# A change to a kernel

A Trainium2 kernel in raw Bass. Each change is traced through the code before it is run; then its result is given, and at the end why.

## The inputs

From the reference program:

~~~python
D_MODEL = 1024
BATCH = 1
SEQ = 256
DEPTH = 2
HEAD_DIM = 64
CONV_CH = 512
CONV_K = 3
FOX_HEADS = 8
FOX_WIDTH = FOX_HEADS * HEAD_DIM
EVEN_IN = 3 * CONV_CH + 3 * FOX_WIDTH + FOX_HEADS
Q_BLOCK = 128
NSA_GROUPS = 4
NSA_HPG = 4
NSA_HEADS = NSA_GROUPS * NSA_HPG
NSA_WIDTH = NSA_HEADS * HEAD_DIM
NSA_KV = NSA_GROUPS * HEAD_DIM
CMP_LEN = 32
CMP_STRIDE = 16
SLC_LEN = 64
SLC_TOPN = 16
WINDOW = 512
SLC_QCHUNK = 16
ODD_IN = NSA_WIDTH + 6 * NSA_KV + 3 * NSA_HEADS
REL_BUCKETS = 32
REL_MAX_DIST = 128
PEER_HEADS = 8
PEER_NKEYS = 128
PEER_EXPERTS = PEER_NKEYS * PEER_NKEYS
PEER_QDIM = 128
PEER_TOPK = 16
PEER_CHUNK = 128
N_EVEN = (DEPTH + 1) // 2
N_ODD = DEPTH // 2
EPS = 1e-6
NEG_INF = -1e30
FORCE_SCORE = 1e6
N_HEADS = D_MODEL // HEAD_DIM
SWA_Q_HEADS = N_HEADS // 2
SWA_KV_HEADS = max(1, SWA_Q_HEADS // 4)
MOBA_HEADS = N_HEADS - SWA_Q_HEADS
SWA_WIDTH = SWA_Q_HEADS * HEAD_DIM
SWA_KV_WIDTH = SWA_KV_HEADS * HEAD_DIM
MOBA_WIDTH = MOBA_HEADS * HEAD_DIM
def setup_inputs(seed=0):
    out = dict(first_inputs(seed))
    for name, value in second_inputs(seed + 1).items():
        if name != "x":
            out[name + "_2"] = value
    return out
def setup_inputs(seed=0):
    import zlib
    import numpy as np
    out = dict(_drawn_inputs(seed))
    spreads = {}
    factors = {'ada_b': 3.166,
     'even_q_g': 8.0,
     'even_k_g': 8.0,
     'odd_b_gate': 48.79,
     'odd_q_g': 8.0,
     'odd_k_g': 8.0,
     'odd_cmp_pos': 4.393,
     'ada_b_2': 2.764,
     'mix_b_in_2': 5.7,
     'attn_sinks_2': 4.736,
     'group_gain_2': 8.207,
     'rel_table': 4.234}
    for name, (base, spread) in spreads.items():
        noise = np.random.default_rng([zlib.crc32(name.encode()), seed]).standard_normal(out[name].shape)
        drawn = base * np.exp(spread * noise) if base else spread * noise
        out[name] = jnp.asarray(drawn.astype(out[name].dtype))
    for name, factor in factors.items():
        out[name] = (out[name] * factor).astype(out[name].dtype)
    return out
~~~

## The kernel

This version passes the check below. Parts that the changes do not touch are left out, as marked.

~~~python
import math
from contextlib import ExitStack
import numpy as np
import concourse.bass as bass
from concourse import mybir
F32 = mybir.dt.float32
F32R = mybir.dt.float32r
U32 = mybir.dt.uint32
ALU = mybir.AluOpType
ACT = mybir.ActivationFunctionType
AX = mybir.AxisListType
P = 128
S = 256
TT = S // P
D = 1024
KD = D // P
# ... lines 17 to 24 left out
FF = 2816
NF = FF // P
NE = 128
# ... lines 28 to 46 left out
NVEC = 30
# ... lines 48 to 71 left out
FFN_UNITS = 3 * NF
HYB_UNITS = 2 + 16 + 8
HYB_SPLIT = 12 + 8
PHASES = ["mix0", "peer0", "mix1", "peer1", "ffn0", "hyb0", "ffn1", "ffn2", "hyb1", "ffn3"]
_SIZE = {"mix0": MIX0_UNITS, "mix1": MIX1_UNITS, "peer": PEER_UNITS, "ffn": FFN_UNITS, "hyb": HYB_UNITS}
def phase_units(name):
    return _SIZE[name] if name in _SIZE else _SIZE[name[:-1]]
def program(nc, xT, par, tab, vrow, cond, ada, stream, out):
# ... lines 80 to 82 left out
    for ph in phases:
# ... lines 84 to 90 left out
    for ph in PHASES:
        split0[ph] = nsplit
        nsplit += {"p": 2 * NE - NPLAIN, "f": 3 * NF, "h": HYB_SPLIT, "m": 0}[ph[0]]
    xhi0, xlo0 = {}, {}
    xhis = xlos = 0
    for ph in PHASES:
# ... lines 97 to 99 left out
    norm_no = {"mix0": 0, "peer0": 1, "mix1": 2, "peer1": 3}
    k = 4
    for ph in PHASES[4:]:
        norm_no[ph] = k
        k += 2
    with ExitStack() as ctx:
        place = {}
        def sb(name, shape, dt=F32):
            place[name] = -(-nc.sbuf_base // 32) * 32
            return ctx.enter_context(nc.sbuf_tensor(name, shape, dt))
        def over(name, other, shape, at=0, dt=F32R):
            return nc.alloc_sbuf_tensor_at(name, shape, dt, offset=place[other] + 4 * at)
        def sem(name):
# ... lines 113 to 118 stand in the diff
        hT = sb("hT", [P, KD, S])
        ring = sb("ring", [P, SLOTS, UNIT])
        mods = sb("mods", [P, NVEC, KD])
        prm = sb("prm", [P, NPAR])
# ... lines 123 to 129 stand in the diff
        pick = sb("pick", [P, 7, NE])
        flat = arena[:].rearrange("p a b -> p (a b)")
# ... lines 132 to 137 left out
        def pc(name, i=0, n=None):
            a, w = COL[name]
            return prm[:, a + i:a + i + (w - i if n is None else n)]
        ident, ones, bd, iota = pc("ident"), pc("ones"), pc("bd"), pc("iota")
        eps = small[:, 0:1]
        sq = cut(KD * S).rearrange("p (a b) -> p a b", a=KD)
# ... lines 144 to 160 left out
        assert og_at % 8 == 0 and late_at % 8 == 0 and late_at >= og_at + 2 * KD * S and late_at >= sum_at + 2 * NF * S
# ... lines 162 to 175 left out
        rows = cut(4).rearrange("p (a b) -> p a b", a=2)
# ... lines 177 to 200 left out
        ada_start = cut(FIRST * D).rearrange("p (a n) -> p a n", a=FIRST)
        assert used[0] <= ffn_at
        adaw = score[:].rearrange("p a g n -> p (a g n)").rearrange("p (a n) -> p a n", a=SLOTS)
        cond_late = hT[:].rearrange("p a b -> p (a b)")[:, 0:D]
        used[0] = end_at
        cond_ffn = cut(D)
        ada_ffn = cut(SLOTS * D).rearrange("p (a n) -> p a n", a=SLOTS)
        used[0] = sum_at
        hparts = over("hidden_parts", "arena", [P, 2, NF, S], sum_at)
        cut(2 * NF * S)
# ... lines 211 to 213 left out
        r_si = sb("r_si", [P, 16, TOPK], U32)
        r_sif = pick[:, 2:4, :].rearrange("p a b -> p (a b)").rearrange("p (g k) -> p g k", g=16)
        r_cv = pick[:, 4, :].rearrange("p (g k) -> p g k", g=PH)
        r_ci = sb("r_ci", [P, PH, TOPK], U32)
        r_ab = sb("r_ab", [P, 2, NE], U32)
        r_abf = pick[:, 5:7, :]
        r_out = sb("r_out", [P, TT, 3, NE])
        r_outT = sb("r_outT", [P, 3, S])
# ... lines 222 to 243 left out
        ysb = flat[:, NE * S - TT * D:].rearrange("p (t n) -> p t n", t=TT)
        pq = stat
        xt = x[:].rearrange("p a b -> p (a b)").rearrange("p (t d) -> p t d", t=TT)
# ... lines 247 to 253 stand in the diff
        o_root, o_inv = tok[:, 20:24], tok[:, 24:28]
        passed = sem("passed")
# ... lines 256 to 321 left out
        og_sum = sem("og_sum")
        og_std = sem("og_std")
# ... lines 324 to 331 stand in the diff
        y_rooted = sem("y_rooted")
        x_squared = sem("x_squared")
        x_halved = sem("x_halved")
# ... lines 335 to 375 left out
            return PHASES.index(ph) >= 4
        def row_no(ph):
            return PHASES.index(ph) - 3
        def row_of(ph):
            return arow[:, 1 if ph.startswith("hyb") else 0, :]
        def piece_of(a, k):
            return a[:, k // 2, k % 2 * 512:(k % 2 + 1) * 512]
        def hx(kt):
            return ps[4 + kt // 2][:, kt % 2 * S:(kt % 2 + 1) * S]
        def next_hyb(ph):
            i = PHASES.index(ph) + 1
            return PHASES[i] if i < len(PHASES) and PHASES[i].startswith("hyb") else None
# ... lines 388 to 416 left out
        def parts_of(unit, n):
            if n in (split0["ffn0"] - 2, split0["ffn0"] - 1):
                return late[:, n % 2, :], low_of(unit)
            if n in (split0["ffn1"] + 2, split0["ffn2"] + 2, split0["ffn3"] + 2):
                return spare[:], low_of(unit)
            extra = late if n >= split0["ffn0"] else early
            four = n >= split0["ffn0"] or any(0 <= n - split0[ph] < DIRECT - NPLAIN for ph in ("peer0", "peer1"))
# ... lines 424 to 431 left out
        def _(sp):
            sp.dma_start(cond_early, cond[0:1, 0:D].to_broadcast([P, D])).then_inc(c_in, 16)
# ... lines 434 to 469 left out
        def _(pe):
# ... lines 471 to 490 left out
            def products_first(banks, unit, n, x_from, h_from):
# ... lines 492 to 505 left out
                for e, (out, (hi, lo)) in enumerate(zip(banks, parts)):
# ... lines 507 to 511 left out
            def products_t(bank, unit, n=P, it=0, per=0, brow=None):
                w = slot_of(unit)
                wait_unit(pe, unit, it, per)
                for tt in range(TT):
# ... lines 516 to 519 left out
                    if brow is not None:
                        mm = pe.matmul(out, ones[0:1, :], brow, start=False, stop=True)
                mm.then_inc(unit_done, 1)
            def busy(k, bank=ps[3]):
                for _ in range(k):
                    pe.matmul(bank[:, 0:P], ones, ones, start=True, stop=True)
            def sum_two(no, q):
                pe.wait_ge(sq_ready, 4 * no + q + 1)
                for kt in (2 * q, 2 * q + 1):
                    mm = pe.matmul(ps[0][:, 0:S], ones, sq[:, kt, :], start=(kt == 0), stop=(kt == KD - 1))
                if q == 3:
                    mm.then_inc(ss_ready, 1)
# ... lines 532 to 543 stand in the diff
                    for kt in range(KD):
                        mm = pe.matmul(hx(kt)[:, tt * P:(tt + 1) * P], xt[:, tt, kt * P:(kt + 1) * P], stat[:, tt, 0:P],
                                       start=True, stop=True)
# ... lines 547 to 550 left out
            def finish(unit, n, banks, lhs):
                parts = [parts_of(unit + e, n + e) for e in range(2)]
                for tt in range(TT):
                    toks = slice(tt * P, (tt + 1) * P)
                    for b in range(2):
                        cols = slice(b * 512, (b + 1) * 512)
                        for e, (hi, lo) in enumerate(parts):
# ... lines 558 to 567 left out
            def scores(g, k, inst):
# ... lines 569 to 575 left out
                else:
                    row = inst.get("row")
                    for tt in range(TT):
                        out = bank[:, 0:P] if tt == 0 else bank[:, P:TW]
                        n = P * (tt + 1)
                        mm = pe.matmul(out, inst["q"][h, tt * P:(tt + 1) * P], inst["k"][h, 0:n],
                                       start=True, stop=row is None)
                        if row is not None:
                            mm = pe.matmul(out, ones[0:1, :], row(n), start=False, stop=True)
# ... lines 585 to 618 left out
            def spread(unit, n, f):
                hi, lo = parts_of(unit, n)
                pe.wait_ge(wlo_ready, n + 1)
                for tt in range(TT):
                    toks = slice(tt * P, (tt + 1) * P)
                    for c, (part, w) in enumerate(((0, hi), (0, lo), (1, hi))):
                        for b in range(2):
                            mm = pe.matmul(ps[4 + 2 * tt + b][:, :], hparts[:, part, f, toks], w[:, b * 512:(b + 1) * 512],
                                           start=f == 0 and c == 0, stop=False)
                mm.then_inc(unit_done, 1)
# ... lines 629 to 643 left out
            def mix0(u):
# ... lines 645 to 675 left out
                insts = [dict(half=f, kind="full", q=qs_all[:, r], k=ks[:, r], begins=True, ends=True, last=f == 1,
                              v=[v_sb[:, 2 * r + b, f * HD:f * HD + HD] for b in range(2)],
                              row=lambda n, hd=2 * r + f: cumrow[0:1, hd, 0:n]) for r in range(4) for f in range(2)]
# ... lines 679 to 861 left out
            def hyb(ph, l, u):
# ... lines 863 to 917 left out
                for grp in range(2):
                    for tt in range(TT):
                        for kt in range(4):
                            mm = pe.matmul(ps[3][:, 2 * grp + tt:2 * grp + tt + 1], sq[:, 4 * grp + kt, tt * P:(tt + 1) * P],
                                           ones[:, 0:1], start=(kt == 0), stop=(kt == 3))
# ... lines 923 to 930 left out
            def ffn(ph, no, u):
                n = split0[ph]
                def column(c, it):
                    pe.wait_ge(ffn_h, it * 4 + (NF * no + c + 1))
# ... lines 935 to 937 left out
                pe.wait_ge(ffn_h, NF * no + 2)
                products_first([ps[w][:, 0:S] for w in range(3)], u, n, xlo0[ph], KD * norm_no_h[ph])
                products_split(ps[3][:, 0:S], u + 3, n + 3, xparts[:, 0], xparts[:, 1])
                with pe.Fori(0, NF // 4) as i:
# ... lines 942 to 959 stand in the diff
                keys = pc("keys", l * NE, NE)
                def query(hd):
# ... lines 962 to 1013 left out
                for k in range(DIRECT, DIRECT + BEFORE):
                    if k == DIRECT + 2:
                        for tt in range(TT):
                            pe.wait_ge(route_ready, TT * l + tt + 1)
                            for w, out in enumerate((ps[4][:, 0:S], route_j, route_g)):
                                mm = pe.transpose(out[:, tt * P:(tt + 1) * P], r_out[:, tt, w, :], ident)
# ... lines 1020 to 1034 left out
                ends = 8 if l else 4
                with pe.Fori(0, (NE - ends) // 4 - 1) as i:
                    for k in range(4, 8):
# ... lines 1038 to 1048 stand in the diff
                                                      x[:, kt, tt * P:(tt + 1) * P], ident)
                            mm.then_inc(x_turned, 1)
# ... lines 1051 to 1060 left out
                for b in range(2):
                    pe.wait_ge(y_act, b + 1)
                    pe.wait_ge(y_dve, b + 1)
                    for k in range(4 * b, 4 * b + 4):
                        for tt in range(TT):
                            c0 = (k % 2) * S + tt * P
                            mm = pe.transpose(ps[k // 2][:, c0:c0 + P], ysb[:, tt, k * P:(k + 1) * P], ident)
# ... lines 1068 to 1070 left out
            for ph in phases:
                if late_phase(ph):
                    turn_x(PHASES.index(ph) - 4, ps[0] if phases[phases.index(ph) - 1].startswith("hyb") else ps[3])
                elif ph != "peer1":
                    sum_squares(norm_no[ph])
                if ph != "mix0" and not late_phase(ph):
                    busy(13, ps[4])
                if ph == "mix0":
                    pe.wait_ge(tab_ready, 1)
                    for a, name in enumerate(("rel", "rel2")):
# ... lines 1081 to 1088 left out
                elif ph == "mix1":
                    mix1(u)
                elif ph.startswith("peer"):
                    peer(ph, int(ph[-1]), u)
                elif ph.startswith("ffn"):
                    ffn(ph, int(ph[-1]), u)
                else:
                    hyb(ph, int(ph[-1]), u)
        @block.scalar
        def _(act):
            def high(unit, n, it=0, per=0):
                hi, _ = parts_of(unit, n)
                wait_unit(act, unit, it, per)
                nc.scalar.copy(hi, raw_of(unit)).then_inc(whi_ready, 1)
            def have(func):
                act.drain()
                nc.scalar.activation(small[:, 30:31], eps, func)
            def norm_in(no, ph):
                i = phases.index(ph)
                have(ACT.Sqrt)
                for q in range(4):
                    if i:
                        act.wait_ge(x_ready, KD * (i - 1) + 2 * q + 2)
                    nc.scalar.activation(sq[:, 2 * q:2 * q + 2, :], x[:, 2 * q:2 * q + 2, :], ACT.Square).then_inc(sq_ready, 1)
                act.wait_ge(ss_ready, no + 1)
                nc.scalar.activation(stat[:, 0], ps[0][:, 0:S], ACT.Sqrt, bias=eps, scale=1.0 / D).then_inc(std_ready, 1)
                if ph.startswith("peer"):
                    have(ACT.Gelu_apprx_tanh)
            def shift(ph, vec):
                n = norm_no_h[ph]
                for kt in range(KD):
                    act.wait_ge(mid_ready, KD * n + kt + 1)
                    nc.scalar.activation(hT[:, kt, :], hT[:, kt, :], ACT.Identity, bias=mods[:, vec, kt:kt + 1]).then_inc(h_ready, 1)
            def turned_in(ph):
                no = PHASES.index(ph) - 4
                for kt in range(KD):
                    act.wait_ge(hx_ready, 4 * no + kt // 2 + 1)
                    out = xparts[:, 0, kt, :] if ph.startswith("ffn") else hT[:, kt, :]
                    nc.scalar.activation(out, hx(kt), ACT.Identity, bias=mods[:, vec_of(ph), kt:kt + 1],
# ... lines 1128 to 1138 stand in the diff
            def x_rooted_of(ph, tt):
                no = PHASES.index(ph) - 3
                act.drain()
                act.wait_ge(x_halved, TT * no + tt + 1)
                nc.scalar.activation(x_root[:, tt:tt + 1], x_sum[:, 2 * tt + 1:2 * tt + 2], ACT.Sqrt,
                                     bias=x_half[:, tt:tt + 1], scale=1.0 / D).then_inc(x_rooted, 1)
            def norm_out(ph, unit_last):
                no = PHASES.index(ph) - 4
                more = ph != phases[-1]
                def y_square(k):
                    if ph.startswith("hyb"):
                        act.wait_ge(y_mixed, 4 * int(ph[-1]) + k + 1)
                        y = piece_of(yt, k)
                    else:
                        if k < 3:
                            act.wait_ge(y_bank, 3 * row_no(ph) + k + 1)
# ... lines 1155 to 1158 left out
                def y_rooted_of(tt):
                    act.drain()
                    act.wait_ge(y_halved, TT * no + tt + 1)
                    nc.scalar.activation(y_root[:, tt:tt + 1], y_sum[:, 2 * tt + 1:2 * tt + 2], ACT.Sqrt,
                                         bias=y_half[:, tt:tt + 1], scale=1.0 / D).then_inc(y_rooted, 1)
# ... lines 1164 to 1182 left out
            def head_norm(c, bank, n=S, b=0, sums=ps[3]):
                nc.scalar.activation(hsq[:, 0:n], bank[:, 0:n], ACT.Square).then_inc(hn_sq, 1)
                act.wait_ge(hn_ss, c + 1)
                nc.scalar.activation(hstd[:, b, 0:n], sums[:, 0:n], ACT.Sqrt, bias=eps, scale=1.0 / HD).then_inc(hn_std, 1)
# ... lines 1187 to 1213 left out
            def mix0(u):
# ... lines 1215 to 1235 left out
                def conv(r):
# ... lines 1237 to 1239 left out
                    nc.scalar.copy(ccs, ps[(3 * r) % 2][:, 0:S]).then_inc(conv_c, 1)
# ... lines 1241 to 1251 left out
            def mix1(u):
# ... lines 1253 to 1282 left out
                def filled(j):
                    if j < 4:
                        wait_used(act, u + j)
                        nc.scalar.copy(kcv[:, j, :], ps[2 + j % 2][:, 0:S]).then_inc(kv_raw, 1)
# ... lines 1287 to 1303 left out
                    elif j == 16:
                        act.wait_ge(cmp_mm, 2)
                        nc.scalar.copy(vc_sb[0:NCMP, :, :], ps[3][0:NCMP, 0:2 * P].rearrange("p (a b) -> p a b", a=2)).then_inc(cmp_vc, 1)
                    elif j in (23, 27):
# ... lines 1308 to 1311 left out
                        nc.scalar.activation(sq[:, 2 * p:2 * p + 2, :], raw, ACT.Square).then_inc(hn_sq, 1)
# ... lines 1313 to 1327 left out
            def hyb(ph, l, u):
                n = split0[ph]
                act.drain()
                for q in range(4):
                    nc.scalar.copy(xparts[:, 0, 2 * q:2 * q + 2, :], hT[:, 2 * q:2 * q + 2, :]).then_inc(xhi_ready, 1)
# ... lines 1333 to 1335 left out
                nc.scalar.copy(v_sb[:, 2:4, :], ps[2][:, 0:S].rearrange("p (a b) -> p a b", a=2)).then_inc(v_ready, 1)
                wait_used(act, u + 2)
                nc.scalar.copy(v_sb[:, 0:2, :], ps[0][:, 0:S].rearrange("p (a b) -> p a b", a=2)).then_inc(v_ready, 1)
# ... lines 1339 to 1343 left out
                def gained(r):
# ... lines 1345 to 1347 left out
                    nc.scalar.activation(sq[:, chunk, :], oT[:, chunk, :], ACT.Square).then_inc(osq_ready, 1)
                for i in range(4):
# ... lines 1350 to 1362 left out
                    if i < 3:
                        wait_used(act, b + 3)
                        e = 4 * ((i + 1) % 2)
                        nc.scalar.copy(v_sb[:, e:e + 2, :], ps[0][:, 0:S].rearrange("p (a b) -> p a b", a=2)).then_inc(v_ready, 1)
# ... lines 1367 to 1376 left out
                have(ACT.Sqrt)
# ... lines 1378 to 1382 left out
                nc.scalar.activation(o_root, ps[3][:, 0:4], ACT.Sqrt, bias=eps, scale=1.0 / 512).then_inc(og_std, 1)
# ... lines 1384 to 1390 left out
            def ffn(ph, no, u):
# ... lines 1392 to 1395 left out
                def column(c, it=0, per=0, seen=0):
# ... lines 1397 to 1404 left out
                    act.wait_ge(ffn_h, seen + (NF * no + c + 3))
                    nc.scalar.copy(hparts[:, 0, seen + c, :], hid[:, c % 2, :]).then_inc(hhi_ready, 1)
                with act.Fori(0, NF // 4) as i:
                    for c in range(4):
                        column(c, i, 8, i * 4)
                for c in range(NF - 2, NF):
                    column(c)
                u, n = u + 2 * NF, n + 2 * NF
                with act.Fori(0, 2) as i:
                    for e in range(8):
                        wait_used(act, u + e, i, 8)
                        high(u + e + 3, n + e + 3, i, 8)
# ... lines 1417 to 1427 stand in the diff
                    if hd >= 2:
                        act.wait_ge(ps_ready, PH * l + hd - 1)
                    nc.scalar.copy(pq[:, hd % 2, :], ps[hd % 2][:, 0:S]).then_inc(pq_ready, 1)
                    act.wait_ge(ps_ready, PH * l + hd + 1)
                    for half in range(2):
                        c = nc.scalar.copy(score[:, :, 2 * hd + half, :],
# ... lines 1434 to 1438 left out
                for q in range(4):
                    nc.scalar.copy(xhi[:, 2 * q:2 * q + 2, :], hT[:, 2 * q:2 * q + 2, :]).then_inc(xhi_ready, 1)
# ... lines 1441 to 1458 left out
                for j in range(DIRECT):
                    gelu(j)
                    if j in EXP_AFTER:
# ... lines 1462 to 1464 left out
                        have(ACT.Gelu_apprx_tanh)
# ... lines 1466 to 1476 left out
                def activations_high(j, slot):
                    nc.scalar.copy(ahi[:, slot, :], arena[:, j, :]).then_inc(ahi_ready, 1)
# ... lines 1479 to 1502 left out
                        high(u + e + 2, n + e + 2, i, 4)
                for k in range(NE - ends, NE - 2):
# ... lines 1505 to 1512 stand in the diff
                            have(ACT.Sqrt)
                        e = k - NE + 6
                        c = nc.scalar.copy(piece_of(xt, e), ps[e][:, :])
# ... lines 1516 to 1531 left out
                for b in range(2):
                    nc.scalar.copy(ysb[:, 0, b * 512:(b + 1) * 512], ps[4 + b][:]).then_inc(y_act, 1)
# ... lines 1534 to 1537 left out
            for ph in phases:
                if late_phase(ph):
                    turned_in(ph)
                else:
                    norm_in(norm_no[ph], ph)
                    if ph == "mix0":
                        act.wait_ge(ada_read, 2)
                    shift(ph, vec_of(ph))
# ... lines 1546 to 1548 left out
                elif ph == "mix1":
                    mix1(u)
                elif ph.startswith("peer"):
                    peer(ph, int(ph[-1]), u)
                elif ph.startswith("ffn"):
                    ffn(ph, int(ph[-1]), u)
                else:
                    hyb(ph, int(ph[-1]), u)
# ... lines 1557 to 1560 left out
        def _(dve):
# ... lines 1562 to 1566 left out
            def norm_low(ph, xl, xh, freed=None):
                for q in range(4):
                    if freed is not None and q < 3:
                        dve.wait_ge(h_free, freed + q + 1)
                    elif freed is not None:
# ... lines 1572 to 1575 left out
            def norm_in(ph, vec, gain):
                V.scalar_tensor_tensor(out=acol[:], in0=mods[:, vec + 1, :], scalar=1.0, in1=gain, op0=ALU.add, op1=ALU.mult)
                if ph != "mix0":
                    dve.wait_ge(std_ready, norm_no[ph] + 1)
                    V.reciprocal(stat[:, 1], stat[:, 0])
                dve.drain()
                for kt in range(KD):
                    V.scalar_tensor_tensor(out=hT[:, kt, :], in0=x[:, kt, :], scalar=acol[:, kt:kt + 1], in1=stat[:, 1],
                                           op0=ALU.mult, op1=ALU.mult).then_inc(mid_ready, 1)
            def gain_of(ph):
# ... lines 1586 to 1600 stand in the diff
            def x_halved_of(ph, tt):
                no = PHASES.index(ph) - 3
                halved(x_half[:, tt:tt + 1], x_sum[:, 2 * tt:2 * tt + 1], x_squared, 4 * no + 2 * tt + 1, x_halved)
            def x_scaled_of(ph, tt):
# ... lines 1605 to 1608 left out
                V.tensor_scalar(stat[:, tt, 0:P], ident, x_inv[:, tt:tt + 1], None, ALU.mult).then_inc(x_scaled, 1)
            def turned_in(ph):
                vec = vec_of(ph)
                for q in range(4):
                    dve.wait_ge(h_ready, KD * norm_no_h[ph] + 2 * q + 2)
                    for kt in (2 * q, 2 * q + 1):
                        V.tensor_scalar(hT[:, kt, :], hx(kt), acol[:, kt:kt + 1], mods[:, vec, kt:kt + 1], ALU.mult, ALU.add)
# ... lines 1616 to 1618 left out
            def y_arrived(ph, k):
                if k < 3:
                    dve.wait_ge(y_bank, 3 * row_no(ph) + k + 1)
                else:
                    wait_used(dve, start[ph] + phase_units(ph) - 1)
            def add_gated(ph):
                nxt = next_ffn(ph)
# ... lines 1626 to 1632 stand in the diff
                    V.tensor_tensor(out=piece_of(yt, k), in0=ps[Y_BANK[k // 2][k % 2]][:, :],
                                    in1=row[:, k % 2 * 512:(k % 2 + 1) * 512], op=ALU.mult)
                    dve.drain()
# ... lines 1636 to 1647 left out
            def add_normed(ph):
                no = PHASES.index(ph) - 4
                hybrid = ph.startswith("hyb")
                more = ph != phases[-1]
                row = row_of(ph)
                nxt = next_ffn(ph)
# ... lines 1654 to 1660 stand in the diff
                    y_arrived(ph, k)
                    V.scalar_tensor_tensor(out=piece_of(yt, k), in0=ps[HYB_OUT[1][k // 2][k % 2]][:, :],
                                           scalar=o_inv[:, 2 + k // 2:3 + k // 2], in1=piece_of(yt, k),
                                           op0=ALU.mult, op1=ALU.add).then_inc(y_mixed, 1)
                def gate(k):
                    if hybrid:
# ... lines 1667 to 1670 left out
                    V.tensor_tensor(out=piece_of(gated, k), in0=y, in1=row[:, k % 2 * 512:(k % 2 + 1) * 512], op=ALU.mult)
# ... lines 1672 to 1677 left out
                def add(k):
                    V.scalar_tensor_tensor(out=piece_of(xt, k), in0=piece_of(gated, k), scalar=y_inv[:, k // 2:k // 2 + 1],
                                           in1=piece_of(xt, k), op0=ALU.mult, op1=ALU.add).then_inc(x_ready, 2)
                if hybrid:
# ... lines 1682 to 1723 left out
            def add_plain(ph, vec):
# ... lines 1725 to 1729 left out
                for n in range(KD):
                    if turned:
                        dve.wait_ge(y_turned, 4 * int(ph[-1]) + n // 2 + 1)
                    V.scalar_tensor_tensor(out=x[:, n, :], in0=y_of(n, 0 if turned else 4), scalar=mods[:, vec + 2, n:n + 1], in1=x[:, n, :],
                                           op0=ALU.mult, op1=ALU.add).then_inc(x_ready, 1)
                dve.drain()
            def head_norm(c, out, bank, gcol, n=S, b=0):
# ... lines 1737 to 1740 left out
                V.scalar_tensor_tensor(out=out, in0=bank[:, 0:n], scalar=gcol, in1=hrec[:, 0:n],
                                       op0=ALU.mult, op1=ALU.mult).then_inc(hn_out, 1)
# ... lines 1743 to 1792 left out
            def ada_take(v, c):
                dve.drain()
                V.tensor_tensor(out=mods[:, v, :], in0=vsum[:, c, :],
                                in1=pc("adab").rearrange("p (v k) -> p v k", v=NVEC)[:, v, :], op=ALU.add).then_inc(ada_read, 1)
# ... lines 1797 to 1801 left out
            def mix0(u):
# ... lines 1803 to 1811 left out
                V.scalar_tensor_tensor(out=ftmp[0:8, 1, :], in0=ftmp[0:8, 0, :], scalar=-1.0, in1=ftmp[0:8, 0, :],
                                       op0=ALU.mult, op1=ALU.min).then_inc(logf_ready, 1)
# ... lines 1814 to 1834 left out
                V.tensor_tensor_scan(cum[0:8, :], ftmp[0:8, 2, :], ftmp[0:8, 1, :], 0.0, ALU.mult, ALU.add).then_inc(cum_ready, 1)
# ... lines 1836 to 1838 left out
                def conv_mid(r):
                    dve.wait_ge(conv_c, r + 1)
                    wait_used(dve, u + 3 * r + 1)
                    V.tensor_tensor(out=u_pad[:, 2:S + 2], in0=ps[(3 * r + 1) % 2][:, 0:S], in1=ccs, op=ALU.mult).then_inc(conv_u, 1)
# ... lines 1843 to 1851 left out
                def conv_end(r):
                    dve.drain()
                    wait_used(dve, u + 3 * r + 2)
                    V.tensor_tensor(out=oT[:, r, :], in0=ps[(3 * r + 2) % 2][:, 0:S], in1=conv_t[:, 0, :],
                                    op=ALU.mult).then_inc(conv_out, 1)
# ... lines 1857 to 1873 left out
            def mix1(u, vec):
# ... lines 1875 to 1887 left out
                V.tensor_tensor(out=gsum, in0=ps[7][:, 0:TT * 48].rearrange("p (a b) -> p a b", a=TT),
                                in1=pc("bgate").unsqueeze(1).to_broadcast([P, TT, 48]), op=ALU.add).then_inc(gate_z, 1)
# ... lines 1890 to 1930 left out
                V.tensor_scalar(g3[:, 0, :, 0], g3[:, 0, :, 0], pc("rowmask"), None, ALU.mult).then_inc(gate_ready, 1)
# ... lines 1932 to 1953 left out
            def hyb(ph, l, u):
                bcol = prm[:, COL["mixb"][0] + 13 * l:COL["mixb"][0] + 13 * l + 13]
                def project(out, bank, col, scale):
                    V.tensor_scalar(out, bank[:, 0:S], col, scale, ALU.add, ALU.mult).then_inc(q_ready, 1)
# ... lines 1958 to 1974 left out
                def gained_low(r):
                    chunk = r // 2 + 4 * (r % 2)
                    dve.wait_ge(og_ready, KD * l + r + 1)
                    V.scalar_tensor_tensor(out=og[:, 1, chunk, :], in0=oT[:, chunk, :], scalar=prm[:, g0 + chunk:g0 + chunk + 1],
                                           in1=og[:, 0, chunk, :], op0=ALU.mult, op1=ALU.subtract).then_inc(og_low, 1)
# ... lines 1980 to 2020 left out
            def ffn(ph, no, u):
                n = split0[ph]
                m = ADA_FFN + 32 * no
                for f in range(NF):
# ... lines 2025 to 2032 left out
                    dve.wait_ge(silu_ready, NF * no + f + 1)
# ... lines 2034 to 2036 left out
                    V.tensor_tensor(out=hid[:, e, :], in0=ps[2 * e + 1][:, 0:S], in1=sl[:, e, :],
                                    op=ALU.mult).then_inc(ffn_h, 1)
                    low(g + 4, k + 4)
                    dve.wait_ge(hhi_ready, NF * no + f + 1)
                    V.tensor_tensor(out=hparts[:, 1, f, :], in0=hid[:, e, :], in1=hparts[:, 0, f, :],
                                    op=ALU.subtract).then_inc(hlo_ready, 1)
                u, n = u + 2 * NF, n + 2 * NF
                for f in range(NF - 2):
                    if f < NF - 3:
                        low(u + f + 3, n + f + 3)
# ... lines 2047 to 2056 stand in the diff
                u += PH
                n = split0[ph] - NPLAIN
                steps, lows = [0], [NPLAIN + POOL_LOWS]
# ... lines 2060 to 2073 left out
                def gates(tt):
# ... lines 2075 to 2080 left out
                    V.tensor_tensor(out=e3, in0=e3, in1=r_rec.unsqueeze(2).to_broadcast([P, PH, TOPK]),
                                    op=ALU.mult).then_inc(route_ready, 1)
# ... lines 2083 to 2171 left out
                def unit_times(j, it=0, per=0):
                    dve.wait_ge(gelu_ready, it * per + (NE * l + j + 3))
                    V.tensor_tensor(out=arena[:, it * per + j, :], in0=gel_of(j), in1=arena[:, it * per + j, :],
                                    op=ALU.mult).then_inc(unit_mult, 1)
                def weigh(g, it=0, per=0):
                    dve.wait_ge(g_ready, it * per + (S // 4 * l + g + 3))
                    a = arena[:].rearrange("p j (c b t) -> p j c b t", b=GB, t=4)[:, :, it + g // GB, g % GB, :]
                    V.tensor_tensor(out=a, in0=ps[4 + g % 2][:].rearrange("p (t j) -> p j t", t=4), in1=a,
                                    op=ALU.mult).then_inc(g_read, 1)
                def columns_hot(g, it=0, per=0):
                    dve.wait_ge(hot_ready, it * per + (S // 4 * l + g + 1))
                    V.tensor_tensor(out=hot_j[:, g % 2], in0=iota.unsqueeze(1).to_broadcast([P, 4, NE]),
                                    in1=route_j.rearrange("p (c b t) -> p c b t", b=GB, t=4)[:, it + g // GB, g % GB, :]
                                    .unsqueeze(2).to_broadcast([P, 4, NE]), op=ALU.is_equal).then_inc(column_ready, 1)
# ... lines 2186 to 2232 left out
                for e in range(NE):
# ... lines 2234 to 2236 left out
                    if e >= 8 and e % 5 in (0, 2):
                        if m == EARLY + 48 * l:
                            dve.wait_ge(c_ready, 2 + l)
# ... lines 2240 to 2246 stand in the diff
                    return
                wait_used(dve, u + NE - 1)
# ... lines 2249 to 2267 left out
            V.tensor_scalar(tabs[0:32, h0:h0 + 512], tabs[0:32, h0:h0 + 512], -1.0, None, ALU.mult).then_inc(tab_ready, 1)
# ... lines 2269 to 2275 left out
            for ph in phases:
                vec = vec_of(ph)
                if not late_phase(ph):
                    norm_in(ph, vec, pc("norm", KD * norm_no[ph], KD))
                elif ph.startswith("ffn"):
# ... lines 2281 to 2284 left out
                elif ph == "mix1":
                    mix1(u, vec)
                elif ph.startswith("peer"):
                    peer(ph, int(ph[-1]), u)
                elif ph.startswith("ffn"):
                    ffn(ph, int(ph[-1]), u)
                else:
                    hyb(ph, int(ph[-1]), u)
# ... lines 2293 to 2299 left out
        def _(pool):
# ... lines 2301 to 2316 left out
            def mix1():
# ... lines 2318 to 2331 left out
                def blocks(a):
                    pool.wait_ge(kv_raw, 2 * a + 2)
                    for c in range(2):
                        src = kcv[:, 2 * a + c, :]
                        toks = bass.AP(src.tensor, src.offset, [list(src.ap[0]), [1, CMP_LEN], [16, NCMP]])
                        G.tensor_tensor(out=blk[:, a, :, c, :], in0=toks,
                                        in1=pc("pos", a * CMP_LEN, CMP_LEN).unsqueeze(2).to_broadcast([P, CMP_LEN, NCMP]),
# ... lines 2339 to 2348 left out
            def hyb(ph, l):
# ... lines 2350 to 2352 left out
                for i in range(4):
                    for e in range(2):
# ... lines 2355 to 2360 stand in the diff
                for k in range(NPLAIN, NPLAIN + POOL_LOWS):
                    low(start[ph] + PH + k, split0[ph] + k - NPLAIN)
# ... lines 2363 to 2367 left out
                for g in range(S // 4):
                    pool.wait_ge(g_ready, S // 4 * l + g + 1)
                    pool.wait_ge(column_ready, S // 4 * l + g + 1)
                    for w in range(2):
                        m = G.tensor_tensor(out=hot[:, g % 2, w, :, :], in0=hot_j[:, g % 2],
                                            in1=parts[w][:, 4 * g:4 * g + 4].unsqueeze(2).to_broadcast([P, 4, NE]), op=ALU.mult)
# ... lines 2374 to 2379 left out
                pool.dma_start(cond_late, cond[0:1, l * D:(l + 1) * D].to_broadcast([P, D])).then_inc(c_late_in, 16)
                pool.dma_start(x[:], x_home).then_inc(x_back, 16)
                pool.wait_ge(g_read, S // 4 * (l + 1) + GB)
                m = EARLY + 48 * l
                for q in range(m, m + 48):
# ... lines 2385 to 2399 stand in the diff
                    pool.dma_start(bias_rows[16 * a:16 * a + 16], erow[0:16, a, :]).then_inc(bias_written, 16)
                pool.wait_ge(bias_written, 32)
            for ph in phases:
                if ph == "mix0":
                    mix0()
                elif ph == "mix1":
                    mix1()
                elif ph.startswith("peer"):
# ... lines 2408 to 2414 stand in the diff
norm_no_h = {ph: i for i, ph in enumerate(PHASES)}
def column_units(w):
# ... lines 2417 to 2437 left out
def weight_stream(a):
# ... lines 2439 to 2444 left out
    def experts(l):
        u = a["peer_u"][l].reshape(NE, NE, KD, P).transpose(1, 3, 2, 0).reshape(NE, P, UNIT)
        v = a["peer_v"][l].reshape(NE, NE, D).transpose(1, 0, 2)
# ... lines 2448 to 2548 left out
~~~

## The check

Each version is built for the chip and then run in the instruction-level simulator with its race detector on. The run must end, and the outputs must be finite and agree with the reference within bounds. A version can fail by a data race, a semaphore race, a deadlock, NaN or inf, wrong values, a read of memory that it has not written, or a refusal by the build. The simulator fills memory that was never written with NaN and refuses most reads of bytes that still belong to an earlier tile. The race detector takes semaphore waits and drains, with what follows from them, as order. Queue order serves between TensorE's matmuls and transposes, except in the row-tile case below; on another engine it does not order a compute instruction's write after an earlier compute instruction's read, whatever the distance. It also counts as data races, when nothing orders them, two engines on one PSUM bank and 32-partition quadrant, reads included; two matmuls from different row tiles of one tiling mode into one bank and quadrant; and two Pool instructions in which different Q7 cores both read or both write the same 16 partitions, the cores being counted from each operand's start partition. A wait on an engine's compute instruction covers its earlier compute instructions. Most reads of SBUF or PSUM bytes last written under another tensor's name are refused, padding included.

## Change 1, to the kernel above

~~~diff
--- before.py
+++ after.py
@@ -113,6 +113,7 @@
             return ctx.enter_context(nc.semaphore(name))
         bias_rows = nc.dram_tensor("bias_rows", (32, 512), F32).ap()
         bias_tiles = nc.dram_tensor("bias_tiles", (32, P, TW), F32).ap()
+        gate_home = nc.dram_tensor("gate_home", (7, D), F32).ap()
         x_home = nc.dram_tensor("x_home", (P, KD, S), F32).ap()
         ps = [ctx.enter_context(nc.psum_tensor(f"ps{i}", [P, 512], F32)) for i in range(8)]
         x = sb("x", [P, KD, S])
@@ -123,7 +124,7 @@
         stat = sb("stat", [P, 2, S])
         acol = sb("acol", [P, KD])
         small = sb("small", [P, 64])
-        tok = sb("tok", [P, 32])
+        tok = sb("tok", [P, 48])
         arena = sb("arena", [P, NE, S])
         score = sb("score", [P, TT, 16, NE])
         whi = sb("unit_high", [P, 2, UNIT], F32R)
@@ -247,7 +248,7 @@
         yt = gtmp[:].rearrange("p a b -> p (a b)").rearrange("p (t d) -> p t d", t=TT)
         hyb_yt = over("turned_outputs", "score", [P, TT, D], dt=F32)
         junk = sq.rearrange("p a b -> p (a b)").rearrange("p (q n) -> p q n", q=4)
-        spread_rows = sq.rearrange("p a b -> p (a b)").rearrange("p (r k n) -> p r k n", r=2, k=KD)
+        gate_cols = tok[:, 32:48].rearrange("p (r k) -> p r k", r=2)
         spare = over("unit_high_spare", "pick", [P, UNIT])
         y_sum, y_half, y_root, y_inv = tok[:, 0:4], tok[:, 4:6], tok[:, 6:8], tok[:, 8:10]
         x_sum, x_half, x_root, x_inv = tok[:, 10:14], tok[:, 14:16], tok[:, 16:18], tok[:, 18:20]
@@ -324,8 +325,8 @@
         og_inv = sem("og_inv")
         first_mixed = sem("first_mixed")
         y_mixed = sem("y_mixed")
-        row_spread = sem("row_spread")
-        row_summed = sem("row_summed")
+        gate_made = sem("gate_made")
+        row_home = sem("row_home")
         row_ready = sem("row_ready")
         y_squared = sem("y_squared")
         y_halved = sem("y_halved")
@@ -532,12 +533,6 @@
             def sum_squares(no):
                 for q in range(4):
                     sum_two(no, q)
-            def sum_row(ph, bank):
-                pe.wait_ge(row_spread, row_no(ph) + 1)
-                for b in range(2):
-                    mm = pe.matmul(ps[bank + b][:, :], ones, spread_rows[:, bank // 2, 4 * b:4 * b + 4, :]
-                                   .rearrange("p k n -> p (k n)"), start=True, stop=True)
-                mm.then_inc(row_summed, 1)
             def turn_x(no, bank):
                 for tt in range(TT):
                     pe.wait_ge(x_scaled, TT * no + tt + 1)
@@ -942,18 +937,12 @@
                     for c in range(2, 6):
                         column(c, i)
                 u, n = u + 2 * NF, n + 2 * NF
-                for f in range(18):
+                for f in range(NF - 2):
                     pe.wait_ge(hlo_ready, NF * no + f + 1)
                     spread(u + f, n + f, f)
                 pe.wait_ge(hlo_ready, NF * (no + 1))
-                rows = [ph, next_hyb(ph)] if next_hyb(ph) else [ph]
-                for k, name in enumerate(rows):
-                    sum_row(name, 2 * k)
-                for f in range(18, NF - 2):
-                    spread(u + f, n + f, f)
                 pe.wait_ge(wlo_ready, n + NF)
                 finish(u + NF - 2, n + NF - 2, Y_BANK, lambda e, part, toks: hparts[:, part, NF - 2 + e, toks])
-                pe.wait_ge(row_ready, row_no(rows[-1]) + 1)
                 busy(12)
             def peer(ph, l, u):
                 h = lambda kt: hT[:, kt, :]
@@ -1038,11 +1027,8 @@
                         spread_t(u + k, n + k, a + k, i, 4, False, False)
                 if l:
                     for k in range(NE - 8, NE - 2):
-                        if k == NE - 8:
-                            sum_row(ph, 0)
                         if k == NE - 6:
                             pe.wait_ge(x_back, 16 * (l + 1))
-                            pe.wait_ge(row_ready, row_no(ph) + 1)
                             for kt in range(KD):
                                 for tt in range(TT):
                                     mm = pe.transpose(ps[2 * tt + kt // 4][:, kt % 4 * P:(kt % 4 + 1) * P],
@@ -1128,11 +1114,6 @@
                                          scale=acol[:, kt:kt + 1]).then_inc(h_ready, 1)
                 if ph.startswith("ffn"):
                     have(ACT.Silu)
-            def row_copy(ph, bank):
-                act.wait_ge(row_summed, row_no(ph) + 1)
-                row = row_of(ph)
-                nc.scalar.copy(row[:, 0:512], ps[bank][:, :])
-                nc.scalar.copy(row[:, 512:D], ps[bank + 1][:, :]).then_inc(row_ready, 1)
             def x_square(ph, k):
                 act.wait_ge(x_ready, KD * PHASES.index(ph) + 2 * (k + 1))
                 nc.scalar.activation(junk[:, k, :], piece_of(xt, k), ACT.Square, accum_out=x_sum[:, k:k + 1]).then_inc(x_squared, 1)
@@ -1417,11 +1398,7 @@
                 for f in range(16, NF - 3):
                     wait_used(act, u + f)
                     high(u + f + 3, n + f + 3)
-                    if f == 17:
-                        row_copy(ph, 0)
-                        if next_hyb(ph):
-                            row_copy(next_hyb(ph), 2)
-                        have(ACT.Sqrt)
+                have(ACT.Sqrt)
             def peer(ph, l, u):
                 for hd in range(PH):
                     wait_used(act, u + hd)
@@ -1505,8 +1482,6 @@
                     wait_used(act, u + k)
                     activations_high(k + 2, k % 2)
                     high(u + k + 2, n + k + 2)
-                    if l and k == NE - 8:
-                        row_copy(ph, 0)
                     if l and k >= NE - 6:
                         if k == NE - 6:
                             act.wait_ge(x_turned, 1)
@@ -1586,15 +1561,11 @@
                 vec = vec_of(ph)
                 V.scalar_tensor_tensor(out=acol[:], in0=mods[:, vec + 1, :], scalar=1.0,
                                        in1=pc("pre", KD * ((norm_no[ph] - 4) // 2), KD), op0=ALU.add, op1=ALU.mult)
-            def row_columns(col, r):
-                V.tensor_tensor(out=spread_rows[:, r], in0=ident.unsqueeze(1).to_broadcast([P, KD, P]),
-                                in1=col.unsqueeze(2).to_broadcast([P, KD, P]), op=ALU.mult).then_inc(row_spread, 1)
-            def gate_columns(ph, r):
-                V.scalar_tensor_tensor(out=acol[:], in0=mods[:, vec_of(ph) + 2, :], scalar=1.0 if ph.startswith("hyb") else 0.5,
-                                       in1=pc("post", KD * ((norm_no[ph] - 4) // 2), KD), op0=ALU.mult, op1=ALU.mult)
-                dve.drain()
-                row_columns(acol[:], r)
-                dve.drain()
+            def gate_columns(ph):
+                hybrid = ph.startswith("hyb")
+                V.scalar_tensor_tensor(out=gate_cols[:, int(hybrid)], in0=mods[:, vec_of(ph) + 2, :], scalar=1.0 if hybrid else 0.5,
+                                       in1=pc("post", KD * ((norm_no[ph] - 4) // 2), KD), op0=ALU.mult,
+                                       op1=ALU.mult).then_inc(gate_made, 1)
             def halved(out, sums, semaphore, count, signal):
                 dve.wait_ge(semaphore, count)
                 V.tensor_scalar(out, sums, 1.0 / D, EPS, ALU.mult, ALU.add).then_inc(signal, 1)
@@ -1626,7 +1597,7 @@
                 for k in range(2):
                     low(start[nxt] + k, split0[nxt] + k)
                 row = row_of(ph)
-                dve.wait_ge(row_ready, row_no(ph) + 1)
+                dve.wait_ge(row_ready, 16 * (row_no(ph) + 1))
                 dve.wait_ge(xt_ready, 1)
                 def gated(k):
                     y_arrived(ph, k)
@@ -1654,7 +1625,7 @@
                 gated = hyb_yt if hybrid else yt
                 for k in range(2 if nxt else 0):
                     low(start[nxt] + k, split0[nxt] + k)
-                dve.wait_ge(row_ready, row_no(ph) + 1)
+                dve.wait_ge(row_ready, 16 * (row_no(ph) + 1))
                 def mix(k):
                     if k == 0:
                         dve.wait_ge(first_mixed, int(ph[-1]) + 1)
@@ -2047,10 +2018,10 @@
                     if no < 3 and f % 5 in (1, 3, 4):
                         ada_next(m, cond_ffn)
                         m += 1
-                    if f == 5:
-                        gate_columns(ph, 0)
-                    if f == 10 and next_hyb(ph):
-                        gate_columns(next_hyb(ph), 1)
+                    if f == 0:
+                        gate_columns(ph)
+                        if next_hyb(ph):
+                            gate_columns(next_hyb(ph))
                     if f == 12 and ph != phases[-1]:
                         gain_of(phases[phases.index(ph) + 1])
             def peer(ph, l, u):
@@ -2240,7 +2211,6 @@
                         ada_next(m, cond_late)
                         m += 1
                     if l and e == NE - 20:
-                        row_columns(mods[:, vec_of(ph) + 2, :], 0)
                         gain_of(next_ffn(ph))
                 assert m == EARLY + 48 * (l + 1)
                 if l:
@@ -2355,6 +2325,12 @@
                         pool.wait_ge(o_read, i * 2 + (e + pair0[ph] - 1))
                         for f in range(2):
                             bias(e, f, i + (16 + 4 * f) if e == 0 else i * 2 + (24 + f))
+            def row_out(ph, col):
+                row = gate_home[row_no(ph):row_no(ph) + 1, :]
+                pool.dma_start(row.rearrange("a (k p) -> p (a k)", p=P), col).then_inc(row_home, 16)
+            def row_in(ph):
+                pool.wait_ge(row_home, 16 * (row_no(ph) + 1))
+                pool.dma_start(row_of(ph), gate_home[row_no(ph):row_no(ph) + 1, :].to_broadcast([P, D])).then_inc(row_ready, 16)
             def peer(ph, l):
                 pool.wait_ge(x_ready, KD * phases.index(ph))
                 pool.dma_start(x_home, x[:]).then_inc(x_saved, 16)
@@ -2385,15 +2361,31 @@
                     if q >= m + SLOTS:
                         pool.wait_ge(ada_used, q - SLOTS + 1)
                     pool.dma_start(adaw[:, q % SLOTS], ada[q]).then_inc(ada_late[q % SLOTS], 16)
+                if l:
+                    row_out(ph, mods[:, vec_of(ph) + 2, :])
+                    row_in(ph)
             def ffn(ph, no):
                 if no == 0:
                     pool.wait_ge(x_ready, KD * phases.index(ph))
                     pool.dma_start(cond_ffn, cond[0:1, D:2 * D].to_broadcast([P, D])).then_inc(c_late_in, 16)
                 m = ADA_FFN + 32 * no
-                for q in range(m, m + 32):
+                rows = [ph, next_hyb(ph)] if next_hyb(ph) else [ph]
+                for q in range(m, m + (32 if no < 3 else 0)):
                     if q >= ADA_FFN + SLOTS:
                         pool.wait_ge(ada_used, q - SLOTS + 1)
                     pool.dma_start(ada_ffn[:, q % SLOTS], ada[q]).then_inc(ada_late[q % SLOTS], 16)
+                    if q == m + 25:
+                        rows_out(rows)
+                    if q == m + 28:
+                        for name in rows:
+                            row_in(name)
+                if no == 3:
+                    rows_out(rows)
+                    row_in(ph)
+            def rows_out(rows):
+                for name in rows:
+                    pool.wait_ge(gate_made, row_no(name))
+                    row_out(name, gate_cols[:, int(name.startswith("hyb"))])
             def bias_out():
                 pool.wait_ge(tab_ready, 2)
                 for a in range(2):
@@ -2408,7 +2400,7 @@
                     peer(ph, int(ph[-1]))
                 elif ph.startswith("hyb"):
                     hyb(ph, int(ph[-1]))
-                elif ph != "ffn3":
+                else:
                     ffn(ph, int(ph[-1]))
 def vec_of(ph):
     return 3 * PHASES.index(ph)
~~~

### Trace

1. The hunks in order:
- DRAM `gate_home` (7, D) is added. `tok` grows from 32 to 48 columns, 64 bytes per partition.
- `spread_rows` over `sq` goes, and `gate_cols` = `tok[:, 32:48]` as [P, 2, 8] comes.
- Semaphores `row_spread`/`row_summed` become `gate_made`/`row_home`.
- PE loses `sum_row`, the split of the spread loop at 18, and two `row_ready` waits.
- ScalarE loses `row_copy`; `have(ACT.Sqrt)` moves after the loop.
- VectorE `gate_columns` writes `gate_cols` and increments `gate_made`, now at f == 0. The `row_ready` waits become `16 * (row_no(ph) + 1)`.
- Pool gains `row_out`, `row_in` and `rows_out`. `peer` calls the first two for l = 1, `ffn` calls them inside or after its ada loop, and ffn3 now has a Pool part.

2. Shapes and row numbers. `row_no` is index minus 3: peer1 0, ffn0 1, hyb0 2, ffn1 3, ffn2 4, hyb1 5, ffn3 6. Seven rows fit `gate_home`. `row_out` maps DRAM element k*128+p to partition p, column k, shape [128, 8], equal to `col`. `row_in` broadcasts 1024 values over 128 partitions into `arow[:, r, :]`. The old path formed the same thing: ones times a diagonal spread gives entry k*128+p on every partition. Element-wise DRAM writes with a step of 128 are slow descriptors; the Trainium skill calls them inefficient rather than illegal. The values agree.

3. Does the count of `gate_made` fit? ffn0 makes 1 and 2 (ffn0, hyb0), ffn1 makes 3, ffn2 makes 4 and 5, ffn3 makes 6. Pool waits for `row_no(name)`: 1, 2, 3, 4, 5, 6. Each wait names exactly its producing instruction. peer1 has no `gate_made` wait and reads mods directly, as its row number 0 suggests.

4. Are the modulation vectors ready at f == 0? Each vector takes eight ada blocks and each ffn before ffn3 takes 32. The critical one is hyb1's gate, vector 26, produced in ffn2 itself. Its second VectorE loop runs f = 0..19 and takes f%5 in (1,3,4), that is 12 blocks, which leaves 20 for the first loop. Vectors 24 and 25 belong to ffn1; vector 26 is the first eight blocks of ffn2, hence complete before the second loop. The later `ada_take` of vector 27, at block 16, starts with `dve.drain()`. That orders vector 26's write before `gate_columns`. Ffn0 needs 14 and 17, produced in peer1.

5. Can the Pool wait stall the ada flow? In ffn0 Pool issues blocks m through m+25 before asking for `gate_made`. VectorE needs only m through m+19 to reach f == 0, so the increment is reachable. `row_in` after m+28 needs only DMAs already issued. ffn3 has an empty block loop, then `gate_made` 6. No cycle appears.

6. Reuse of `arow` and `gate_cols`. `row_in(ffn0)` overwrites `arow[:, 0]`, last read by peer1's `add_gated` on VectorE; Pool has waited for `gate_made` 1, a later VectorE instruction, and a wait on an instruction covers earlier ones. `arow[:, 1]` for hyb1 is likewise behind `gate_made` 5, after hyb0's reads. `gate_cols[:, 0]` is rewritten in ffn1 only after VectorE passed a `row_ready` wait, which depends on the preceding row's transfers. That last chain rests on the DMA semaphores meaning what their numbers say. The definition of `arow` is left out.

7. Do the numbers on `row_home` identify one DMA? peer1: `row_out` brings 0 to 16 and `row_in` waits for 16, with one transfer outstanding. This case closes.
For ffn0, `rows = [ffn0, hyb0]`. At q == m+25, `rows_out` waits `gate_made` 1, starts DMA A (`row_home` += 16), waits `gate_made` 2, starts DMA B (`row_home` += 16). Nothing between them waits for A. At q == m+28 `row_in(ffn0)` executes `pool.wait_ge(row_home, 16 * (row_no(ph) + 1))`, that is 32. The semaphore starts from 16, and A and B together may bring 48. So 32 can be reached by A alone, by B alone, or by a mixture such as nine engines of A and seven of B.

8. Does something in between order A before B or before that wait? The instructions between are blocks m+26 through m+28 with `ada_used` waits and their own `ada_late` semaphores. `ada_used` comes from the consumption of ada blocks and says nothing about A. Same Pool issue order is not completion order: the Trainium skill's DMA page says nothing orders completion across the sixteen engines, and warns explicitly that two DMAs in flight sharing one semaphore let a wait for the first one's count pass on the second one's increments. The suspicion stands. The following read of `gate_home[1]` can then precede A's write, so an unordered DRAM read also depends on it.

9. ffn1 has a single row: outstanding count 48 to 64, wait 64, clean. ffn2 repeats the ffn0 pattern: 64 plus two DMAs, with a wait for 80 that either can meet. ffn3 waits 112 with one outstanding, clean.

10. `row_ready` has the same form. `row_in(hyb0)` waits `row_home` 48, which says both outgoing writes landed but nothing about ffn0's incoming row. Both broadcasts can then be in flight on `row_ready`; VectorE's wait for 32 comes later, in `add_normed(ffn0)`.

11. Removed PE and ScalarE waits. `row_ready` on PE protected banks 0 to 3 after `row_copy`; with neither `sum_row` nor `row_copy` left, the banks have no such user. `have(ACT.Sqrt)` still follows the Silu work. No unpaired wait on `row_spread` or `row_summed` is printed.

12. Weighing: shapes, values, gate counts and progress hold. The ambiguous waits at `row_home` 32 and 80 exist on every schedule because both DMAs are issued without an intervening completion wait. The earliest is `row_home` 32 in ffn0. The possible stale `gate_home` or `arow` read is its consequence, so the forecast is a semaphore race.

Verdict before the run: it fails with a semaphore race (chance of passing: 22 in 100).

### Result

The version was refused by the build.

~~~text
ValueError: Your last dimension for gate_home ap.ap=[[1, 128], [128, 8]] isn't contiguous! This results in O(n) DMAs for 1 element each. Fix or silence with `dma_start(..., allow_slow_non_contiguous=True)` or `with nc.allow_non_contiguous_dma(reason=...)`, which add [1, 1] padding
  line 2269, in program: @block.gpsimd
  line 2400, in _: peer(ph, int(ph[-1]))
  line 2365, in peer: row_out(ph, mods[:, vec_of(ph) + 2, :])
  line 2330, in row_out: pool.dma_start(row.rearrange("a (k p) -> p (a k)", p=P), col).then_inc(row_home, 16)
~~~

## Trying a fix

The build refuses `row_out`'s DMA for peer1: `gate_home`'s pattern is `[[1, 128], [128, 8]]`. `"a (k p) -> p (a k)"` gives partition p the elements p, p+128, and so on, so the last dimension steps by 128. Step 2 judged this merely slow. The change's rearrangement set it off, for all seven rows. A repair needs unit last steps on both DMAs without the silencing option. Storing p*8+k gives `[[8, 128], [1, 8]]`, and `row_in` stays contiguous, but `arow` is then permuted. Turning `row_in`'s source would only move the refusal, so VectorE's two multiplies must read the row with step 8. Steps 7, 8 and 10 name overlapping transfers: a second fault on `row_home`, and the same form on `row_ready`. Each next transfer must wait for the previous one's full count.

~~~diff
--- before.py
+++ after.py
@@ -380,4 +380,8 @@
         def row_of(ph):
             return arow[:, 1 if ph.startswith("hyb") else 0, :]
+        def quad_of(a):
+            return a.rearrange("p (k n) -> p k n", k=4)
+        def row_piece(row, k):
+            return row.rearrange("p (n k) -> p k n", k=KD)[:, k % 2 * 4:k % 2 * 4 + 4, :]
         def piece_of(a, k):
             return a[:, k // 2, k % 2 * 512:(k % 2 + 1) * 512]
@@ -1602,6 +1606,6 @@
                 def gated(k):
                     y_arrived(ph, k)
-                    V.tensor_tensor(out=piece_of(yt, k), in0=ps[Y_BANK[k // 2][k % 2]][:, :],
-                                    in1=row[:, k % 2 * 512:(k % 2 + 1) * 512], op=ALU.mult)
+                    V.tensor_tensor(out=quad_of(piece_of(yt, k)), in0=quad_of(ps[Y_BANK[k // 2][k % 2]][:, :]),
+                                    in1=row_piece(row, k), op=ALU.mult)
                     dve.drain()
                 def add(k):
@@ -1640,5 +1644,5 @@
                         dve.wait_ge(y_squared, 4 * no + k + 1)
                         y = ps[Y_BANK[k // 2][k % 2]][:, :]
-                    V.tensor_tensor(out=piece_of(gated, k), in0=y, in1=row[:, k % 2 * 512:(k % 2 + 1) * 512], op=ALU.mult)
+                    V.tensor_tensor(out=quad_of(piece_of(gated, k)), in0=quad_of(y), in1=row_piece(row, k), op=ALU.mult)
                 def y_halved_of(tt):
                     halved(y_half[:, tt:tt + 1], y_sum[:, 2 * tt:2 * tt + 1], y_squared, 4 * no + 2 * tt + 1, y_halved)
@@ -2328,7 +2332,11 @@
             def row_out(ph, col):
                 row = gate_home[row_no(ph):row_no(ph) + 1, :]
-                pool.dma_start(row.rearrange("a (k p) -> p (a k)", p=P), col).then_inc(row_home, 16)
+                if row_no(ph):
+                    pool.wait_ge(row_home, 16 * row_no(ph))
+                pool.dma_start(row.rearrange("a (p k) -> p (a k)", p=P), col).then_inc(row_home, 16)
             def row_in(ph):
                 pool.wait_ge(row_home, 16 * (row_no(ph) + 1))
+                if row_no(ph):
+                    pool.wait_ge(row_ready, 16 * row_no(ph))
                 pool.dma_start(row_of(ph), gate_home[row_no(ph):row_no(ph) + 1, :].to_broadcast([P, D])).then_inc(row_ready, 16)
             def peer(ph, l):
~~~

The stored order p*8+k makes both DMA sides contiguous, and `row_piece` hands VectorE entry k*128+n again, so the values should agree. The two Pool waits only name DMAs already issued, so they add no cycle, and later increments follow the counted ones. The risks are a left-out reader of `arow` in the old order, a left-out `y` of another shape, and storage shared with `arow`, now written by Pool at other times. A pass is somewhat more likely than not. Chance of passing: 62 in 100.

The patched version passed the check.

The run confirms that the build accepts the new layout and that the values agree; the patched version was not run on a chip. The patch cures the refusal and gives up row order in `arow`. It rested on left-out lines for `y` and for other readers of `arow`. The two Pool waits were not tested alone. "Each next transfer must wait" is too strong: separate semaphores would also do. The waits give up the overlap of paired transfers.

## Why change 1 failed

The deciding rule comes from the message: in a raw Bass kernel such as this one, the builder refuses a DMA whose last dimension is not contiguous unless that is allowed explicitly. The Trainium skill's DMA page says that a strided last dimension lowers to one descriptor per element and should be rearranged. Before the change no DMA carried the gate row: TensorE spread it through `sum_row` and ScalarE copied it out in `row_copy`.

On a chip. The build refuses this version, so no program exists and nothing reaches a chip.

The trace in hindsight. Step 2 went wrong. It noticed "Element-wise DRAM writes with a step of 128" and closed the point with "inefficient rather than illegal". That assumed that the builder accepts what the DMA page advises against, while the stride was already on paper.

Steps 7 to 9 named a second fault, ambiguous waits on `row_home`. The build stopped first, and the patched version already orders those transfers, so no run tested it.

Step 12 called the `row_home` 32 ambiguity the earliest failure, but a build refusal comes before any semaphore is simulated.

Step 6 let the reuse of `gate_cols[:, 0]` rest on the `row_ready` numbers, and that closure holds despite step 10. Before ffn1 rewrites the columns, VectorE has passed hyb0's wait for 48, the full count of everything issued so far, and `row_in(hyb0)` was itself issued only after `row_home` 48, when both outgoing copies had landed.

To carry over. When a change to a raw Bass kernel adds a DMA with a rearranged DRAM view, write out its step and count pairs and look at the last one; if its step is above 1, expect the build to refuse it unless it is allowed explicitly, by the call's argument or by the context manager that the message names, and settle that before analysing any ordering.
